# Reordering the small tiled matmuls of the gated-delta block: triangular-inverse off-diagonal blocks and the scan's state update

A Trainium2 kernel in Tile, reviewed for correctness before it was run.

## The reference

~~~python
import math
import numpy as np
import jax
import jax.numpy as jnp
from jax import lax
D_MODEL = 1024
BATCH = 1
SEQ = 256
DEPTH = 2
GRID_W = 64
CTX_LEN = 256
DN_HEADS = 4
DN_HEAD_DIM = 128
DN_WIDTH = DN_HEADS * DN_HEAD_DIM
DN_CONV = 3
DN_CHUNK = 64
SC_WIDTH = 512
SC_CONV = 3
NA_HEADS = 8
NA_HEAD_DIM = 64
NA_WIDTH = NA_HEADS * NA_HEAD_DIM
NA_WIN_R = 8
NA_WIN_C = 16
NA_QBLK_C = 16
NA_KBLK_C = 32
D_FF = 2816
FFN_CONV = 3
N_BRANCH = 3
ROPE_BASE = 10000.0
EPS = 1e-6
IN_SPLITS = (3 * DN_WIDTH, DN_WIDTH, 2 * DN_HEADS, 2 * DN_HEADS, 3 * SC_WIDTH, 3 * NA_WIDTH, N_BRANCH * D_MODEL)
N_IN = sum(IN_SPLITS)
kernel_name = 'hybrid_dit_gdn_shortconv_natten_convffn'
def rms_norm(x, g):
    x32 = x.astype(jnp.float32)
    y = x32 * lax.rsqrt(jnp.mean(x32 * x32, axis=-1, keepdims=True) + EPS)
    return (y * g.astype(jnp.float32)).astype(x.dtype)
def l2norm(x):
    x32 = x.astype(jnp.float32)
    return x32 * lax.rsqrt(jnp.sum(x32 * x32, axis=-1, keepdims=True) + EPS)
def dwconv(x, w):
    K = w.shape[0]
    T = x.shape[1]
    lo = (K - 1) // 2
    xp = jnp.pad(x, ((0, 0), (lo, K - 1 - lo), (0, 0)))
    out = xp[:, 0:T] * w[0]
    for i in range(1, K):
        out = out + xp[:, i:i + T] * w[i]
    return out
def split_cols(p):
    pts = np.cumsum(IN_SPLITS)[:-1].tolist()
    return jnp.split(p, pts, axis=-1)
def axial_rope(T, dim):
    t = jnp.arange(T, dtype=jnp.int32)
    rows = (t // GRID_W).astype(jnp.float32)
    cols = (t % GRID_W).astype(jnp.float32)
    nf = dim // 4
    inv = ROPE_BASE ** (-jnp.arange(nf, dtype=jnp.float32) / nf)
    ang = jnp.concatenate([rows[:, None] * inv, cols[:, None] * inv], axis=-1)
    return jnp.cos(ang), jnp.sin(ang)
def apply_rope(x, cos, sin):
    x1 = x[..., 0::2]
    x2 = x[..., 1::2]
    return jnp.stack([x1 * cos - x2 * sin, x1 * sin + x2 * cos], axis=-1).reshape(x.shape)
def chunk_gated_delta(q, k, v, g, beta, S0):
    B, H, T, dk = q.shape
    dv = v.shape[-1]
    C = DN_CHUNK
    N = T // C
    q = (q * dk ** -0.5).reshape(B, H, N, C, dk)
    k = k.reshape(B, H, N, C, dk)
    v = v.reshape(B, H, N, C, dv)
    beta = beta.reshape(B, H, N, C)
    gc = jnp.cumsum(g.reshape(B, H, N, C), axis=-1)
    tri_incl = jnp.tril(jnp.ones((C, C), dtype=bool))
    tri_strict = jnp.tril(jnp.ones((C, C), dtype=bool), -1)
    diff = gc[..., :, None] - gc[..., None, :]
    decay = jnp.where(tri_incl, jnp.exp(jnp.where(tri_incl, diff, 0.0)), 0.0)
    kk = jnp.einsum('bhncd,bhnsd->bhncs', k, k)
    lmat = jnp.where(tri_strict, beta[..., :, None] * kk * decay, 0.0) + jnp.eye(C, dtype=jnp.float32)
    u = lax.linalg.triangular_solve(lmat, v * beta[..., None], left_side=True, lower=True, unit_diagonal=True)
    w = lax.linalg.triangular_solve(lmat, k * (beta * jnp.exp(gc))[..., None], left_side=True, lower=True, unit_diagonal=True)
    qk = jnp.einsum('bhncd,bhnsd->bhncs', q, k) * decay
    q_dec = q * jnp.exp(gc)[..., None]
    k_dec = k * jnp.exp(gc[..., -1:] - gc)[..., None]
    g_last = jnp.exp(gc[..., -1])
    def step(S, inp):
        u_i, w_i, qk_i, qd_i, kd_i, gl_i = inp
        v_new = u_i - jnp.einsum('bhck,bhkv->bhcv', w_i, S)
        o_i = jnp.einsum('bhck,bhkv->bhcv', qd_i, S) + jnp.einsum('bhcs,bhsv->bhcv', qk_i, v_new)
        S = S * gl_i[..., None, None] + jnp.einsum('bhck,bhcv->bhkv', kd_i, v_new)
        return S, o_i
    to_scan = lambda t: jnp.moveaxis(t, 2, 0)
    S_fin, o = lax.scan(step, S0, (to_scan(u), to_scan(w), to_scan(qk), to_scan(q_dec), to_scan(k_dec), to_scan(g_last)))
    o = jnp.moveaxis(o, 0, 2).reshape(B, H, T, dv)
    return o, S_fin
def gdn_prepare(qkv, a, b, conv_w, a_log, dt_bias, rope):
    B, T, _ = qkv.shape
    qkv = jax.nn.silu(dwconv(qkv, conv_w)).astype(jnp.float32)
    q, k, v = jnp.split(qkv, 3, axis=-1)
    heads = lambda t: t.reshape(B, T, DN_HEADS, DN_HEAD_DIM).transpose(0, 2, 1, 3)
    q = l2norm(heads(q))
    k = l2norm(heads(k))
    v = heads(v)
    if rope is not None:
        q = apply_rope(q, *rope)
        k = apply_rope(k, *rope)
    a = a.astype(jnp.float32).reshape(B, T, 2, DN_HEADS).transpose(2, 0, 3, 1)
    b = b.astype(jnp.float32).reshape(B, T, 2, DN_HEADS).transpose(2, 0, 3, 1)
    g = -jnp.exp(a_log.astype(jnp.float32))[:, None, :, None] * jax.nn.softplus(a + dt_bias.astype(jnp.float32)[:, None, :, None])
    beta = jax.nn.sigmoid(b)
    return q, k, v, g, beta
def gdn_bidir(q, k, v, g, beta, S0f, S0b):
    o_f, S_f = chunk_gated_delta(q, k, v, g[0], beta[0], S0f)
    flip = lambda t: jnp.flip(t, axis=2)
    o_b, S_b = chunk_gated_delta(flip(q), flip(k), flip(v), flip(g[1]), flip(beta[1]), S0b)
    return o_f + flip(o_b), S_f, S_b
def gdn_output(o, z, norm_g):
    B, H, T, dv = o.shape
    o = o.transpose(0, 2, 1, 3)
    o = o * lax.rsqrt(jnp.mean(o * o, axis=-1, keepdims=True) + EPS) * norm_g.astype(jnp.float32)
    o = o * jax.nn.silu(z.astype(jnp.float32)).reshape(B, T, H, dv)
    return o.reshape(B, T, H * dv).astype(z.dtype)
def short_conv(sc_in, conv_w):
    bg, cg, hh = jnp.split(sc_in, 3, axis=-1)
    return bg * dwconv(cg * hh, conv_w)
def neighbourhood_attention(q, k, v, kc, vc, rpb):
    B, T, H, dh = q.shape
    rows = T // GRID_W
    wr = min(NA_WIN_R, rows)
    to_grid = lambda t: t.reshape(B, rows, GRID_W, H, dh).transpose(0, 3, 1, 2, 4)
    qg, kg, vg = to_grid(q), to_grid(k), to_grid(v)
    ncb = GRID_W // NA_QBLK_C
    qcol = np.arange(GRID_W).reshape(ncb, NA_QBLK_C)
    kstart = np.clip(np.arange(ncb) * NA_QBLK_C - NA_WIN_C // 2, 0, GRID_W - NA_KBLK_C)
    kcol = kstart[:, None] + np.arange(NA_KBLK_C)
    cstart = np.clip(qcol - NA_WIN_C // 2, 0, GRID_W - NA_WIN_C)
    col_ok = (kcol[:, None, :] >= cstart[..., None]) & (kcol[:, None, :] < cstart[..., None] + NA_WIN_C)
    col_idx = np.clip(kcol[:, None, :] - qcol[:, :, None] + NA_WIN_C - 1, 0, 2 * NA_WIN_C - 2)
    nl = wr * NA_KBLK_C
    mask = jnp.asarray(np.broadcast_to(col_ok[:, :, None, :], (ncb, NA_QBLK_C, wr, NA_KBLK_C)).reshape(ncb, NA_QBLK_C, nl))
    rpb_c = rpb[:, :, col_idx]
    scale = dh ** -0.5
    def row_block(r):
        rs = jnp.clip(r - wr // 2, 0, rows - wr)
        kr = lax.dynamic_slice_in_dim(kg, rs, wr, axis=2)[:, :, :, kcol]
        vr = lax.dynamic_slice_in_dim(vg, rs, wr, axis=2)[:, :, :, kcol]
        kr = kr.transpose(0, 1, 3, 2, 4, 5).reshape(B, H, ncb, nl, dh)
        vr = vr.transpose(0, 1, 3, 2, 4, 5).reshape(B, H, ncb, nl, dh)
        qr = lax.dynamic_index_in_dim(qg, r, axis=2, keepdims=False).reshape(B, H, ncb, NA_QBLK_C, dh)
        ridx = rs + jnp.arange(wr) - r + NA_WIN_R - 1
        bias = rpb_c[:, ridx].transpose(0, 2, 3, 1, 4).reshape(H, ncb, NA_QBLK_C, nl).astype(jnp.float32)
        s_loc = jnp.einsum('bhnqd,bhnkd->bhnqk', qr, kr).astype(jnp.float32) * scale + bias
        s_loc = jnp.where(mask, s_loc, -1e30)
        s_ctx = jnp.einsum('bhnqd,bhcd->bhnqc', qr, kc).astype(jnp.float32) * scale
        p = jax.nn.softmax(jnp.concatenate([s_loc, s_ctx], axis=-1), axis=-1).astype(v.dtype)
        o = jnp.einsum('bhnqk,bhnkd->bhnqd', p[..., :nl], vr) + jnp.einsum('bhnqc,bhcd->bhnqd', p[..., nl:], vc)
        return o.reshape(B, H, GRID_W, dh)
    o = lax.map(row_block, jnp.arange(rows))
    return o.transpose(1, 0, 3, 2, 4).reshape(B, T, H * dh)
def context_attention(qc, kc, vc):
    B, H, L, dh = qc.shape
    s = jnp.einsum('bhqd,bhkd->bhqk', qc, kc).astype(jnp.float32) * dh ** -0.5
    p = jax.nn.softmax(s, axis=-1).astype(vc.dtype)
    return jnp.einsum('bhqk,bhkd->bhqd', p, vc).transpose(0, 2, 1, 3).reshape(B, L, H * dh)
def merge(y_a, y_b, y_c, gates, w_pa, w_pb, w_pc, w_o):
    g_a, g_b, g_c = jnp.split(jax.nn.sigmoid(gates), N_BRANCH, axis=-1)
    return (g_a * (y_a @ w_pa) + g_b * (y_b @ w_pb) + g_c * (y_c @ w_pc)) @ w_o
def token_mixing(h, hc, w_in, dn_conv_w, dn_a_log, dn_dt_bias, dn_norm_g, sc_conv_w, na_rpb, w_pa, w_pb, w_pc, w_o, rope, need_ctx):
    B, T, _ = h.shape
    L = hc.shape[1]
    qkv, z, a, b, sc_in, na_in, gates = split_cols(h @ w_in)
    qkv_c, z_c, a_c, b_c, sc_in_c, na_in_c, gates_c = split_cols(hc @ w_in)
    cq, ck, cv, cg, cb = gdn_prepare(qkv_c, a_c, b_c, dn_conv_w, dn_a_log, dn_dt_bias, None)
    S0 = jnp.zeros((B, DN_HEADS, DN_HEAD_DIM, DN_HEAD_DIM), jnp.float32)
    o_c, S_f, S_b = gdn_bidir(cq, ck, cv, cg, cb, S0, S0)
    lq, lk, lv, lg, lb = gdn_prepare(qkv, a, b, dn_conv_w, dn_a_log, dn_dt_bias, rope)
    o_l, _, _ = gdn_bidir(lq, lk, lv, lg, lb, S_f, S_b)
    y_a = gdn_output(o_l, z, dn_norm_g)
    y_b = short_conv(sc_in, sc_conv_w)
    nq, nk, nv = [t.reshape(B, T, NA_HEADS, NA_HEAD_DIM) for t in jnp.split(na_in, 3, axis=-1)]
    nqc, nkc, nvc = [t.reshape(B, L, NA_HEADS, NA_HEAD_DIM).transpose(0, 2, 1, 3) for t in jnp.split(na_in_c, 3, axis=-1)]
    y_c = neighbourhood_attention(nq, nk, nv, nkc, nvc, na_rpb)
    y = merge(y_a, y_b, y_c, gates, w_pa, w_pb, w_pc, w_o)
    if not need_ctx:
        return y, None
    yc = merge(gdn_output(o_c, z_c, dn_norm_g), short_conv(sc_in_c, sc_conv_w), context_attention(nqc, nkc, nvc), gates_c, w_pa, w_pb, w_pc, w_o)
    return y, yc
def conv_ffn(h, w_up, conv_w, conv_b, w_down):
    u = dwconv(h @ w_up, conv_w) + conv_b
    a, b = jnp.split(u, 2, axis=-1)
    return (jax.nn.silu(a) * b) @ w_down
def setup_inputs(seed: int = 0) -> dict:
    key = jax.random.key(seed)
    ks = jax.random.split(key, 24)
    f32 = jnp.float32
    nrm = lambda k, shape, s: jax.random.normal(k, shape, f32) * s
    dt = jnp.exp(jax.random.uniform(ks[11], (DEPTH, 2, DN_HEADS), f32, math.log(1e-3), math.log(1e-1)))
    return {
        'x': nrm(ks[0], (BATCH, SEQ, D_MODEL), 1.0),
        'c': nrm(ks[1], (BATCH, D_MODEL), 1.0),
        'ctx': nrm(ks[2], (BATCH, CTX_LEN, D_MODEL), 1.0),
        'c_ctx': nrm(ks[3], (D_MODEL,), 1.0),
        'norm1_g': 1.0 + nrm(ks[4], (DEPTH, D_MODEL), 0.02),
        'norm2_g': 1.0 + nrm(ks[5], (DEPTH, D_MODEL), 0.02),
        'w_ada': nrm(ks[6], (DEPTH, D_MODEL, 6 * D_MODEL), 0.5 * D_MODEL ** -0.5),
        'b_ada': nrm(ks[7], (DEPTH, 6 * D_MODEL), 0.01),
        'w_in': nrm(ks[8], (DEPTH, D_MODEL, N_IN), D_MODEL ** -0.5),
        'dn_conv_w': nrm(ks[9], (DEPTH, DN_CONV, 3 * DN_WIDTH), DN_CONV ** -0.5),
        'dn_a_log': jnp.log(jax.random.uniform(ks[10], (DEPTH, 2, DN_HEADS), f32, 1.0, 16.0)),
        'dn_dt_bias': dt + jnp.log(-jnp.expm1(-dt)),
        'dn_norm_g': 1.0 + nrm(ks[12], (DEPTH, DN_HEAD_DIM), 0.02),
        'sc_conv_w': nrm(ks[13], (DEPTH, SC_CONV, SC_WIDTH), SC_CONV ** -0.5),
        'na_rpb': nrm(ks[14], (DEPTH, NA_HEADS, 2 * NA_WIN_R - 1, 2 * NA_WIN_C - 1), 0.1),
        'w_pa': nrm(ks[15], (DEPTH, DN_WIDTH, D_MODEL), DN_WIDTH ** -0.5),
        'w_pb': nrm(ks[16], (DEPTH, SC_WIDTH, D_MODEL), SC_WIDTH ** -0.5),
        'w_pc': nrm(ks[17], (DEPTH, NA_WIDTH, D_MODEL), NA_WIDTH ** -0.5),
        'w_o': nrm(ks[18], (DEPTH, D_MODEL, D_MODEL), D_MODEL ** -0.5),
        'w_up': nrm(ks[19], (DEPTH, D_MODEL, 2 * D_FF), D_MODEL ** -0.5),
        'ffn_conv_w': nrm(ks[20], (DEPTH, FFN_CONV, 2 * D_FF), FFN_CONV ** -0.5),
        'ffn_conv_b': nrm(ks[21], (DEPTH, 2 * D_FF), 0.01),
        'w_down': nrm(ks[22], (DEPTH, D_FF, D_MODEL), D_FF ** -0.5),
        'final_norm_g': 1.0 + nrm(ks[23], (D_MODEL,), 0.02),
    }
def reference(x, c, ctx, c_ctx, norm1_g, norm2_g, w_ada, b_ada, w_in, dn_conv_w, dn_a_log, dn_dt_bias, dn_norm_g, sc_conv_w, na_rpb, w_pa, w_pb, w_pc, w_o, w_up, ffn_conv_w, ffn_conv_b, w_down, final_norm_g):
    T = x.shape[1]
    rope = axial_rope(T, DN_HEAD_DIM)
    xc = ctx
    for l in range(DEPTH):
        need_ctx = l < DEPTH - 1
        mod = (jax.nn.silu(c) @ w_ada[l] + b_ada[l])[:, None, :]
        mod_c = jax.nn.silu(c_ctx) @ w_ada[l] + b_ada[l]
        sh1, sc1, gt1, sh2, sc2, gt2 = jnp.split(mod, 6, axis=-1)
        sh1c, sc1c, gt1c, sh2c, sc2c, gt2c = jnp.split(mod_c, 6, axis=-1)
        h = rms_norm(x, norm1_g[l]) * (1.0 + sc1) + sh1
        hc = rms_norm(xc, norm1_g[l]) * (1.0 + sc1c) + sh1c
        y, yc = token_mixing(h, hc, w_in[l], dn_conv_w[l], dn_a_log[l], dn_dt_bias[l], dn_norm_g[l], sc_conv_w[l], na_rpb[l], w_pa[l], w_pb[l], w_pc[l], w_o[l], rope, need_ctx)
        x = x + gt1 * y
        h2 = rms_norm(x, norm2_g[l]) * (1.0 + sc2) + sh2
        x = x + gt2 * conv_ffn(h2, w_up[l], ffn_conv_w[l], ffn_conv_b[l], w_down[l])
        if need_ctx:
            xc = xc + gt1c * yc
            h2c = rms_norm(xc, norm2_g[l]) * (1.0 + sc2c) + sh2c
            xc = xc + gt2c * conv_ffn(h2c, w_up[l], ffn_conv_w[l], ffn_conv_b[l], w_down[l])
    return rms_norm(x, final_norm_g)
_drawn_inputs = setup_inputs
def setup_inputs(seed=0):
    import zlib
    import numpy as np
    out = dict(_drawn_inputs(seed))
    spreads = {}
    factors = {'norm1_g': 4.775,
     'norm2_g': 19.992,
     'b_ada': 3.095,
     'dn_norm_g': 63.229,
     'na_rpb': 200.0,
     'ffn_conv_b': 42.687,
     'final_norm_g': 22.92}
    for name, (base, spread) in spreads.items():
        noise = np.random.default_rng([zlib.crc32(name.encode()), seed]).standard_normal(out[name].shape)
        drawn = base * np.exp(spread * noise) if base else spread * noise
        out[name] = jnp.asarray(drawn.astype(out[name].dtype))
    for name, factor in factors.items():
        out[name] = (out[name] * factor).astype(out[name].dtype)
    return out
~~~

## The kernel before

This version passed the check below.

Parts that the change does not touch are left out, as marked.

~~~python
from contextlib import ExitStack, nullcontext
import numpy as np
import concourse.bass as bass
import concourse.tile as tile
from concourse import mybir
from concourse._compat import with_exitstack
F32 = mybir.dt.float32
F32R = mybir.dt.float32r
AF = mybir.ActivationFunctionType
ALU = mybir.AluOpType
AX = mybir.AxisListType
PSUM = bass.MemoryType.PSUM
P = 128
D = 1024
KD = D // P
L = 2
T = 256
N2 = 2 * T
NH = 4
C = 64
NAH = 8
FT = 22
EPS = 1e-6
NEG = -1e30
_PAR = {}
# ... lines 26 to 30 left out
NPAR = _o
_CON = {}
# ... lines 33 to 37 left out
NCON = _o
TB = {"tmp": 3, "tg": 2}
WR, WS = 3, (3, 4)
YSP = (1, 0)
PRB = (3, 2)
NPX = 1
QW = (0, 0)
QX = 2
NT = (2, 2)
PINT = (1, 0)
TRK = (1, 1)
CUT = (((1, 1), (1, 1), (2, 1), (1, 2)), ((1, 1), (1, 1), (2, 2), (1, 1)))
GBK = (0,)
PRE = (12, 13, 14, 15, 20, 21)
ADT = (0, 32, 16, 32)
LOD = (12, 13, 14, 15, 20, 21, 22, 23, 16, 17, 18, 19) + tuple(range(24, 36))
LDT = (0, 10, 14, 0)
CTO, CTD = (2, 0), 1
NC0, NUP, HLE = 4, 2, 0
SQT, SQ0 = 4, 1
RQE, OTE, ATE, KDQ, KDC = (0, 0), 1, 0, 0, 0
BRO = (0, 1, 2)
SPIN = (0, 0)
FILL = ((3, 0, 0, 0), (0, 3, 2, 2))
UT = 0
QO = (0, 1)
LOE = ((0, 0, 3, 0), (4, 2, 3, 2))
PB = (3, 3, 2)
NQ, NK, NV, GK, GQ, GV, SCT, ZT, GT = 0, 4, 8, 12, 16, 20, 24, 36, 40
@with_exitstack
def trunk(ctx, tc, xin, cin, cbin, con, par, w_ad0, w_ada, w_in, w_ab, bias, w_p, w_o, w_up, w_dn, out, dbg=None):
    nc = tc.nc
    V, A, G, PE = nc.vector, nc.scalar, nc.gpsimd, nc.tensor
    RQ = [(V, G)[i] for i in RQE]
    st = ctx.enter_context(tc.tile_pool(name="st", bufs=1))
    wp = ctx.enter_context(tc.tile_pool(name="wp", bufs=2))
    pp = ctx.enter_context(tc.tile_pool(name="pp", bufs=PB[0], space=PSUM))
    pg = ctx.enter_context(tc.tile_pool(name="pg", bufs=PB[1], space=PSUM))
    pq = ctx.enter_context(tc.tile_pool(name="pq", bufs=PB[2], space=PSUM))
    cst = st.tile([P, NCON], F32, name="cst")
    G.dma_start(cst, con)
    pars = []
    for l in range(L):
        t = st.tile([P, NPAR], F32, name=f"par{l}")
# ... lines 82 to 93 left out
    dummy = st.tile([P, 1], F32, name="dummy")
    epsc = st.tile([P, 1], F32, name="epsc")
    V.memset(epsc, EPS)
    nAs = [st.tile([P, 8], F32, name=f"nA{l}") for l in range(L)]
# ... lines 98 to 100 left out
    def tmp(name, tag="tmp"):
        return wp.tile([P, 512], F32, tag=tag, bufs=TB[tag], name=name)
    def pbank(name):
        return pp.tile([P, 512], F32, tag="pp", name=name)
    def gbank(name):
        return pg.tile([P, 512], F32, tag="pg", name=name)
    def abank(name):
        return pq.tile([P, 512], F32, tag="pq", name=name)
    def wraw(src, n, name):
        t = wp.tile([P, 1024], F32, tag="wraw", bufs=WR, name=name)
        nc.sync.dma_start(t[:, :n], src)
        return t[:, :n]
    def araw(src):
        t = wp.tile([P, 1024], F32, tag="araw", bufs=2, name="araw")
# ... lines 115 to 136 left out
    def wsplit(src, k, m=128, pool=None, bufs=None, dst=None, lod_=None):
# ... lines 138 to 142 left out
        else:
            hi = pool.tile([P, 8, 128], F32R, tag="whi", bufs=bufs, name="whi")[:, :k, :m]
            lo = pool.tile([P, 8, 128], F32R, tag="wlo", bufs=bufs, name="wlo")[:, :k, :m]
# ... lines 146 to 150 left out
        E_ = G if lo_every[0] and lo_n[0] % lo_every[0] == 0 else V
# ... lines 152 to 169 left out
    ALLN, LAT = slice(0, N2), slice(T, N2)
    def left(name, l):
        return tc.tile_pool(name=f"{name}{l}", bufs=1, reuse_waits="tile")
    def right(name, l):
        return tc.tile_pool(name=f"{name}{l}", bufs=1, side="right", reuse_waits="tile")
    X0 = ExitStack()
    x = X0.enter_context(left("x0", 0)).tile([P, KD, N2], F32, name="x0")
    a0p = X0.enter_context(left("a0", 0))
    s0p = X0.enter_context(left("s0", 0))
    cc = a0p.tile([P, KD, 32], F32, name="cc")
    nc.sync.dma_start(cc, cin)
    A.activation(cc, cc, AF.Silu)
    mods = [st.tile([P, 2, 48], F32, name=f"mod{l}") for l in range(L)]
    def ada_first(q, pool):
        ps = abank("adaps")
        for k2 in range(4):
            r = pool.tile([P, 1024], F32, tag="a0", bufs=16, name="a0")
# ... lines 187 to 204 left out
    macc = st.tile([P, 2, 8], F32, name="macc")
# ... lines 206 to 224 left out
    OTB = (pbank, gbank, abank)[OTE]
    ATC, KDE, NAX = (A.copy, V.tensor_copy, G.tensor_copy)[ATE], (V, G)[KDQ], 1
# ... lines 227 to 270 left out
    def rstd_bc(stat, p):
        nt = (stat.parts[p].stop - stat.parts[p].start) // P
        sm = wp.tile([P, 16], F32, tag="nsm", bufs=1, name="nsm")
# ... lines 274 to 279 left out
    class Norm:
        def __init__(self, stat, x, l, gname, sc_idx, sh_idx, hh, hl):
            self.stat, self.x, self.l, self.hh, self.hl = stat, x, l, hh, hl
            self.gs, self.sc, self.sh = _PAR[gname][0], sc_idx * 8, sh_idx * 8
            self.mc = wp.tile([P, 2, 8], F32, tag="mcol", bufs=2, name="mcol")
# ... lines 285 to 316 left out
    hh = hp.tile([P, KD, N2], F32R, name="hh")
    hl = hp.tile([P, KD, N2], F32R, name="hl")
    stat = Stat(a0p.tile([P, N2], F32, name="sa"), ALLN)
    WX = ExitStack()
    for j in range(KD):
        stat.add(x, j)
    for l in range(L):
        last = l == L - 1
        NA_ = LAT if last else ALLN
        NW = NA_.stop - NA_.start
        N0 = NA_.start
        SQ = (1,) if last else (0, 1)
        ns = len(SQ)
        OW = slice(0, NW)
# ... lines 331 to 333 left out
        if l == 0:
            cb[:] = [wsp[0][0].tile([P, 2, D], F32, name="cb")]
# ... lines 336 to 340 left out
        def before(q):
# ... lines 342 to 352 left out
            if q == QW[l]:
                raw = wraw(w_ab[l].rearrange("p a b -> p (a b)"), KD * 16, "wr").rearrange("p (a b) -> p a b", b=16)
                A.copy(wab[:, :, 0:16], raw)
                V.tensor_tensor(wab[:, :, 16:32], raw, wab[:, :, 0:16].bitcast(F32), ALU.subtract)
                for i in range(NT[l]):
# ... lines 358 to 361 left out
        first = {}
        def pin(mm, on):
            if on and PINT[l]:
                tc.keep_in_program_order(mm)
        ends = {}
        def ab_chunk(k, n):
            mms = [(hh, 32), (hl, 16)]
            for i, (x_, w) in enumerate(mms if k == 0 else mms[::-1]):
                mm = PE.matmul(first["ab"][:w, n], wab[:, k, :w], x_[:, k, n], start=k == 0 and w == 32, stop=k == KD - 1 and w == 32)
                pin(mm, i == 0)
            return mm
        def mm3_chunk(t, k, n):
            hi, lo = pre[t]
            for i, (a, b) in enumerate(((hi, hh), (hi, hl), (lo, hh))):
                mm = PE.matmul(first[t][:, n], a[:, k, :], b[:, k, n], start=k == 0 and i == 0, stop=k == KD - 1 and i == 2)
                pin(mm, i == 0)
            return mm
        def after(j, p, n):
            if j < 2 * QW[l]:
                return
            if not first:
                first["ab"] = pbank("pab")
                for i in range(NT[l]):
                    first[GK + i] = (gbank if i in GBK else pbank)("prj")
            ts = ["ab"] + [GK + i for i in range(NT[l])]
            if TRK[l]:
# ... lines 388 to 393 left out
        if l == 0:
            norm = Norm(stat, x, l, "n1g", 1, 0, hh, hl)
        for p, n in enumerate(stat.parts):
            norm.rstd(p) if p not in norm.bc else None
            for j in range(KD):
# ... lines 399 to 408 left out
        def proj(ti, n, name="prj", bank=pbank):
# ... lines 410 to 412 left out
            ps = bank(name)
            mm3(ps[:, : n.stop - n.start], w, hh, hl, KD, n, True, True)
            return ps
        RX = ExitStack()
        rp = RX.enter_context(left("r", l))
        q_ = rp.tile([P, NH, NW], F32, name="q_")
        y_b = rp.tile([P, 4, NW], F32, name="y_b")
        ktok = rp.tile([P, 2, 2, NH, P], F32, name="ktok")
        KX = ExitStack()
        k_ = KX.enter_context(left("kx", l)).tile([P, NH, N2], F32, name="k_")
        GX = ExitStack()
        gv = GX.enter_context(left("gv", l))
        v_ = gv.tile([P, NH, N2], F32, name="v_")
        BX = ExitStack()
        gk = BX.enter_context(right("gk", l))
        SX = ExitStack()
        g1 = SX.enter_context(right("g1", l))
        vpr = g1.tile([P, 2, 2, NH, P], F32, name="vpr")
        cols = gk.tile([P, 736], F32, name="cols")
        oacc = gk.tile([P, ns, 2, NH, P], F32, name="oacc")
        attn = g1.tile([P, 2, ns, 2, NH, C], F32, name="attn")
        wts = [g1.tile([P, NH, P], F32, name=f"wt{o}") for o in range(2)]
        ats = [g1.tile([P, NH, P], F32, name=f"at{i}") for i in range(2)]
        for t in wts + ats:
            G.memset(t, 0.0)
        Tf = g1.tile([P, 2, 16, 32], F32, name="Tf")
        Zc = g1.tile([P, 16, 32], F32, name="Zc")
# ... lines 440 to 445 left out
        def gproj(ti, dst, ci, n):
            for i in range(4):
                ps = proj(ti + i, n, bank=gbank if ti == GK and i in GBK else pbank)
                dv = dst[:, i].rearrange("p (s t) -> p s t", t=T)
                conv3(dv, ps, lambda tap: pcol(l, "dnc", tap * 12 + ci + i), dv.shape[1])
# ... lines 451 to 460 left out
        def sumsq(src, name):
            w = src.shape[2]
            nseq = w // T
            pss = gbank("pss")
            for h in range(NH):
                sq = tmp("sqk", "tg")[:, :w]
                A.activation(sq, src[:, h, :], AF.Square)
                PE.matmul(pss[32 * h : 32 * h + 32, :w], sel, sq, start=True, stop=True)
            ssr = tmp("ssr", "tg")[:, :w]
            A.copy(ssr, pss[:, :w])
            pt = gbank("psst")
            for b in range(2 * nseq):
                PE.transpose(pt[:, b * 128 : (b + 1) * 128], ssr[:, b * 128 : (b + 1) * 128], ident)
# ... lines 474 to 485 left out
        abr = tmp("abr", "tg")[:32]
        A.copy(abr, pab[:32, :])
        pab_t = gbank("pabt")
        for b in range(4):
            PE.matmul(pab_t[:, b * 16 : (b + 1) * 16], abr[:, b * 128 : (b + 1) * 128], K("fold")[:32], start=True, stop=True)
        scr = tmp("scr", "tg")
        abc = scr[:, 0:64].rearrange("p (t o s b h) -> p t o s b h", t=2, o=2, s=2, b=2)
# ... lines 493 to 524 left out
        V.reciprocal(bv, bv)
        pgc = gbank("pgc")
        for o in range(2):
            g_o = gcol[:, o * 16 : (o + 1) * 16]
            PE.matmul(pgc[:, o * 16 : (o + 1) * 16], triI[o], g_o, start=True, stop=True)
            PE.matmul(pgc[:, 32 + o * 16 : 32 + (o + 1) * 16], triS[o], g_o, start=True, stop=True)
            PE.matmul(pgc[:, 64 + o * 32 : 96 + o * 32], halfc[:, o : o + 1].to_broadcast([P, P]), gcol, start=True, stop=True)
        ecn = col(128)
        A.activation(ecn, pgc[:, :128], AF.Exp)
# ... lines 534 to 541 left out
        PX = ExitStack()
        prx = PX.enter_context(right("prx", l))
        X = prx.tile([P, 2, 2, 2, NH, C], F32, name="X")
        E = prx.tile([P, 2, 2, 2, NH, C], F32, name="E")
        def gram(dst, si, s, p, rsrc, c0):
            pk = gbank("gram")
            t0 = s * T + p * P
            for h in range(NH):
                for hf in range(2):
                    a = 64 * hf
                    PE.matmul(pk[a : a + 64, h * 64 : (h + 1) * 64], k_[:, h, t0 + a : t0 + a + 64], rsrc[:, h, c0 + a : c0 + a + 64],
                              start=True, stop=True)
            gr = pk[:, :256].rearrange("p (h c) -> p h c", c=64)
            for o in range(2):
                V.tensor_tensor(dst[:, o, si, p], gr, E[:, o, s, p], ALU.mult)
        for s in range(2):
            for o in range(2):
# ... lines 559 to 561 left out
                G.tensor_tensor(gm, lb, g_os, ALU.mult)
                pe_ = gbank("pe")
                PE.matmul(pe_, triS[o], gm.rearrange("p m c -> p (m c)"), start=True, stop=True)
                ev = E[:, o, s].rearrange("p b h c -> p (b h) c")
                A.activation(ev, pe_.rearrange("p (m c) -> p m c", c=C), AF.Exp)
# ... lines 567 to 587 left out
        Bk = wp.tile([P, 1024], F32, tag="araw", bufs=2, name="Bk").rearrange("p (a b) -> p a b", b=32)
        tm = prb.tile([P, 256], F32, name="tm")
        Tl = prb.tile([P, 2, 16, 32], F32, name="Tl")
        ax = wp.tile([P, 1024], F32, tag="araw", bufs=2, name="ax").rearrange("p (x m c) -> p x m c", x=2, c=32)
        Tt, Yc = ax[:, 0], ax[:, 1]
        XL = Tl
        for o in range(2):
            for pb in range(4):
                fb = o if pb < 2 else 1 - o
                rs = slice(32 * pb, 32 * pb + 32)
                src = X[rs, o].rearrange("p s b h c -> p (s b h) c")[:, :, 32 * (pb % 2) : 32 * (pb % 2) + 32]
                if fb == 0:
                    V.transpose(XL[rs, fb], src)
                else:
                    A.copy(XL[rs, fb], src)
        V.transpose(Bk.rearrange("p r c -> p c r"), XL.rearrange("p f m c -> p c (f m)"))
        G.memset(Bk.rearrange("p a b -> p (a b)")[:, 0:1024:33], 1.0)
# ... lines 605 to 610 left out
        def totok(src, dst):
            for s in range(2):
                for p in range(2):
                    pt = gbank("tk")
                    for h in range(NH):
                        PE.transpose(pt[:, h * 128 : (h + 1) * 128], src[:, h, s * T + p * P : s * T + p * P + P], ident)
                    for hf in range(2):
                        rs = slice(64 * hf, 64 * hf + 64)
                        b = p if hf == 0 else 1 - p
                        A.copy(dst[rs, s, b].rearrange("p h d -> p (h d)"), pt[rs, :])
        totok(k_, ktok)
        A.activation(rinv, rinv, AF.Sqrt)
        rk = col(16)
        V.tensor_tensor(rk, rinv, r2k, ALU.mult)
        rk = paired(rk, 2)
        egr = col(32)
        V.tensor_tensor(o2(egr), o2(egc), rk.unsqueeze(1).to_broadcast([P, 2, 16]), ALU.mult)
        gproj(GV, v_, 8, ALLN)
        totok(v_, vpr)
        gproj(GQ, q_, 4, NA_)
        if QO[l]:
            rope(q_[:, :, T - N0 :], RQ[l])
        sqv = sumsq(q_, "q")
        if not QO[l]:
            rope(q_[:, :, T - N0 :], RQ[l])
        qe = col(8 * ns)
        V.tensor_scalar(qe, sqv, EPS, 128.0 * EPS, ALU.add, ALU.mult)
        qe = paired(qe, ns)
        for si, s in enumerate(SQ):
            for p in range(2):
                gram(attn, si, s, p, q_, s * T + p * P - N0)
        dump(f"q_{l}", q_)
        V.transpose(Tf[:, 0].rearrange("p m c -> p (m c)"), Tl[:, 0].rearrange("p m c -> p (m c)"))
        V.transpose(Tt.rearrange("p m c -> p (m c)"), Tl[:, 1].rearrange("p m c -> p (m c)"))
        V.tensor_copy(Tf[:, 1], Tl[:, 1])
        T_ = [Tf[:, 0], Tf[:, 1]]
        TT_ = [Tl[:, 0], Tt]
        combos = []
        for fb in range(2):
            for hf in range(2):
                o = fb if hf == 0 else 1 - fb
                ps_, pc_ = (2 * hf, 2 * hf + 1) if fb == 0 else (2 * hf + 1, 2 * hf)
                combos.append((fb, o, slice(32 * ps_, 32 * ps_ + 32), slice(32 * pc_, 32 * pc_ + 32), pc_ % 2))
        for fb, o, rs, rc, cp in combos:
            py = gbank("py")
            xo = X[rs, o].rearrange("p s b h c -> p (s b h) c")
            for m in range(16):
                PE.matmul(py[rc, m * 32 : m * 32 + 32], xo[:, m, 32 * cp : 32 * cp + 32], TT_[fb][rs, m], start=True, stop=True)
            A.copy(Yc[rc].rearrange("p m c -> p (m c)"), py[rc, :])
        for fb, o, rs, rc, cp in combos:
            pz = gbank("pz")
            for m in range(16):
                PE.matmul(pz[rs, m * 32 : m * 32 + 32], Yc[rc, m], T_[fb][rc, m], start=True, stop=True)
            A.copy(Zc[rs].rearrange("p m c -> p (m c)"), pz[rs, :])
        PX.close()
        GX.close()
        sc_ = SX.enter_context(right("sc", l))
        def short_conv():
            def fproj(ti):
                hi, lo = win(ti)
                ps = pbank("prj")
                for k in range(KD):
                    for i, (a, b) in enumerate(((hi, hh), (hi, hl), (lo, hh))):
                        mm = PE.matmul(ps[:, OW], a[:, k, :], b[:, k, NA_], start=k == 0 and i == 0, stop=k == KD - 1 and i == 2)
                        if in_scan[0]:
                            tc.keep_in_program_order(mm)
                        yield ps
            for i in range(4):
                cg = tmp("cg")
                for ps in fproj(SCT + 3 * i):
                    yield
                A.copy(cg[:, OW], ps[:, OW])
                for ps in fproj(SCT + 3 * i + 1):
                    yield
                uu = tmp("uu")
                V.tensor_tensor(uu[:, OW], ps[:, OW], cg[:, OW], ALU.mult)
                cv = tmp("cv")
                conv3(cv[:, OW].rearrange("p (s t) -> p s t", t=T), uu, lambda tap: pcol(l, "scc", tap * 4 + i), ns)
                for ps in fproj(SCT + 3 * i + 2):
                    yield
                V.tensor_tensor(y_b[:, i], ps[:, OW], cv[:, OW], ALU.mult)
        in_scan = [SPIN[l]]
        sc_gen = short_conv()
        def fill(n):
            for _ in range(n * FILL[l][3]):
                next(sc_gen, None)
        def mm(*a, **k):
            i_ = PE.matmul(*a, **k)
            if SPIN[l]:
                tc.keep_in_program_order(i_)
        def build(s, n):
            o, b = n % 2, (0, 1, 1, 0)[n]
            m0 = [(s * 2 + pn) * 4 for pn in (b, 1 - b)]
            c0 = ci_(o, s, b, 0)
            wt, atx, kd = wts[o], ats[n % 2], None
            for pb in range(4):
                fb = o if pb < 2 else 1 - o
                rs = slice(32 * pb, 32 * pb + 32)
                mr = slice(m0[pb // 2], m0[pb // 2] + 4)
                ri = rinv[rs, mr].unsqueeze(2).to_broadcast([32, 4, 32])
                V.tensor_tensor(wt[rs, :, 32 * pb : 32 * pb + 32], T_[fb][rs, mr, :], ri, ALU.mult)
                if (pb % 2 == 0) == (fb == 0):
                    cc_ = pb + 1 if pb % 2 == 0 else pb - 1
                    V.tensor_tensor(wt[rs, :, 32 * cc_ : 32 * cc_ + 32], Zc[rs, mr, :], ri, ALU.mult)
            if s in SQ:
                for k2 in range(2):
                    rs = slice(64 * k2, 64 * k2 + 64)
                    ATC(atx[rs, :, 64 * k2 : 64 * k2 + 64], attn[rs, o, SQ.index(s), b if k2 == 0 else 1 - b])
            if not (s == 1 and n == 3):
                kd = sc_.tile([P, NH, P], F32, tag="kd", bufs=2, name="kd")
                KDE.tensor_tensor(kd, ktok[:, s, b], esuf[:, c0 : c0 + 4].unsqueeze(2).to_broadcast([P, NH, P]), ALU.mult)
            return wt, atx, kd
        S = None
        built = build(0, 0)
# ... lines 725 to 728 left out
        for s in range(2):
            for n in range(4):
                o, b = n % 2, (0, 1, 1, 0)[n]
                hf = n % 2
                halves = (slice(64 * hf, 64 * hf + 64), slice(64 - 64 * hf, 128 - 64 * hf))
                chunks = (n, 3 - n)
                c0 = ci_(o, s, b, 0)
                want_o = s in SQ
                si = SQ.index(s) if want_o else None
                fin = s == 1 and n == 3
                wt, atx, kd = built
                if not fin:
                    Sn = sc_.tile([P, NH, 2, P], F32, tag="S", bufs=2, name="S")
                grp = [((2 * g, 2 * g + 1), slice(2 * g, 2 * g + 2)) for g in range(2)]
                col2 = lambda i, o_=0: slice(o_ + i * 128, o_ + (i + 1) * 128)
                pas, rrs = [], []
                for hs, gs in grp:
                    pa = gbank("pa")
                    pas.append(pa)
                    if S is None:
                        rrs.append(vpr[:, s, b, gs])
                        continue
                    if not fin:
                        for d in range(2):
                            gl = egl[halves[d].start // 64][:, c0 + hs[0] : c0 + hs[0] + 2].unsqueeze(2).to_broadcast([P, 2, P])
                            G.tensor_tensor(Sn[:, gs, d], S[:, gs, d], gl, ALU.mult)
                    rr = sc_.tile([P, 2, P], F32, tag="rr", bufs=2, name="rr")
                    rrs.append(rr)
                    for i, h in enumerate(hs):
                        for d in range(2):
                            t0 = s * T + chunks[d] * C
                            mm(pa[halves[d], col2(i)], k_[:, h, t0 : t0 + C], S[:, h, d], start=True, stop=True)
                        V.scalar_tensor_tensor(rr[:, i], pa[:, col2(i)], egr[:, c0 + h : c0 + h + 1], vpr[:, s, b, h], ALU.mult, ALU.subtract)
                fill(FILL[l][0])
                vns = []
                for (hs, gs), pa, rr in zip(grp, pas, rrs):
                    vn = sc_.tile([P, 2, P], F32, tag="vn", bufs=2, name="vn")
                    vns.append(vn)
                    for i, h in enumerate(hs):
                        mm(pa[:, col2(i, 256)], wt[:, h], rr[:, i], start=True, stop=True)
                        sc1 = (br2p if S is None else nbr2p)[:, c0 + h : c0 + h + 1]
                        A.activation(vn[:, i], pa[:, col2(i, 256)], AF.Copy, scale=sc1)
                run_late()
                if not fin:
                    built = build(s + (n == 3), (n + 1) % 4)
                if want_o:
                    pos = []
                    for hs, gs in grp:
                        po = abank("po2")
                        pos.append(po)
                        if S is not None:
                            ot = oacc[:, si, b, gs] if n < 2 else sc_.tile([P, 2, P], F32, tag="ot", bufs=2, name="ot")
                            for i, h in enumerate(hs):
                                for d in range(2):
                                    t0 = s * T + chunks[d] * C - N0
                                    mm(po[halves[d], col2(i)], q_[:, h, t0 : t0 + C], S[:, h, d], start=True, stop=True)
                                A.activation(ot[:, i], po[:, col2(i)], AF.Copy, scale=egc[:, c0 + h : c0 + h + 1])
                            pos[-1] = (po, ot)
                        else:
                            pos[-1] = (po, None)
                fill(FILL[l][1] if want_o and S is not None else FILL[l][2])
                if not fin:
                    for (hs, gs), vn in zip(grp, vns):
                        for d in range(2):
                            pS = gbank("pS")
                            for i, h in enumerate(hs):
                                mm(pS[:, col2(i)], kd[halves[d], h], vn[halves[d], i], start=True, stop=True)
                            psv_ = pS[:, 0:256].rearrange("p (h c) -> p h c", c=128)
                            if S is None:
                                V.tensor_copy(Sn[:, gs, d], psv_)
                            else:
                                V.tensor_tensor(Sn[:, gs, d], Sn[:, gs, d], psv_, ALU.add)
                if want_o:
                    for (hs, gs), vn, (po, ot) in zip(grp, vns, pos):
                        ov = oacc[:, si, b, gs]
                        for i, h in enumerate(hs):
                            mm(po[:, col2(i, 256)], atx[:, h], vn[:, i], start=True, stop=True)
                        def add_out(ov=ov, po=po, ot=ot, first=S is None, n=n):
                            pov = po[:, 256:].rearrange("p (h d) -> p h d", d=128)
                            if first:
                                V.tensor_copy(ov, pov)
                            else:
                                V.tensor_tensor(ov, ov, pov, ALU.add)
                                if n >= 2:
                                    G.tensor_tensor(ov, ov, ot, ALU.add)
                        late.append(add_out)
                else:
                    fill(FILL[l][2])
                if not fin:
                    S = Sn
        run_late()
        in_scan[0] = 0
        dump(f"oacc{l}", oacc)
        SX.close()
        lo_every[0], cuts[0] = LOE[l][1], CUT[l][1]
        for _ in sc_gen:
            pass
        dump(f"y_b{l}", y_b)
        sz = k_[:, :, OW]
        for i in range(4):
            ps = proj(ZT + i, NA_)
            A.activation(sz[:, i], ps[:, OW], AF.Silu)
        y_a = q_
        osm = col(8 * ns)
        for si, s in enumerate(SQ):
            for b in range(2):
                sq = tmp("osq", "tg")
# ... lines 836 to 857 left out
        MX = ExitStack()
# ... lines 859 to 862 left out
        if last:
            yp_ = MX.enter_context(right("yp", l))
            yt = lambda name, pool: pool.tile([P, 4, NW], F32R, name=name)
# ... lines 866 to 868 left out
        with left("at", l) as at:
            for i in range(4):
# ... lines 871 to 874 left out
                bt = at.tile([P, 2, 6, 64], F32, tag="bt", bufs=1, name="bt")
                G.dma_start(bt.rearrange("p a b c -> p (a b c)"), bias[l, i])
                kk = at.tile([P, 2, N2], F32R, tag="kk", bufs=2, name="kk")
                qh = at.tile([P, 2, NW], F32R, tag="qh", bufs=2, name="qh")
                ql = at.tile([P, 2, NW], F32R, tag="ql", bufs=2, name="ql")
                ps = proj(NK + i, ALLN)
                hb = [slice(0, 64), slice(64, 128)]
                for hs in range(2):
                    A.copy(kk[hb[hs], hs], ps[hb[hs]])
                for hs in range(2):
                    V.tensor_tensor(kk[hb[1 - hs], hs], ps[hb[hs]], kk[hb[hs], hs].bitcast(F32), ALU.subtract)
                ps = proj(NQ + i, NA_)
                for hs in range(2):
                    for r in (hs, 1 - hs):
                        A.activation(qh[hb[r], hs], ps[hb[hs], :NW], AF.Copy, scale=0.125)
                for hs in range(2):
                    for r in (hs, 1 - hs):
                        V.scalar_tensor_tensor(ql[hb[r], hs], ps[hb[hs], :NW], 0.125, qh[hb[hs], hs].bitcast(F32), ALU.mult, ALU.subtract)
                if i % 2 == 0:
                    vh = at.tile([P, 2, KD, P], F32R, tag="vh", bufs=1, name="vh")
                    vl = at.tile([P, 2, KD, P], F32R, tag="vl", bufs=1, name="vl")
                    vst = [wp.tile([P, 2, 4, P], F32R, tag="araw", bufs=2, name="vst") for _ in range(2)]
                    for a in range(2):
                        win(NV + i + a, dst=(vh[:, a], vl[:, a]))
                    for b in range(4):
# ... lines 900 to 905 left out
                        pv, vs = ps[:, : 2 * P].rearrange("p (h d) -> p h d", d=64), vst[b // 2][:, b % 2]
                        A.copy(vs[:, :, 0:64], pv)
                        V.tensor_tensor(vs[:, :, 64:P], pv, vs[:, :, 0:64].bitcast(F32), ALU.subtract)
                for si, s in enumerate(SQ):
                    nkt = 4 if s == 1 else 2
                    nk = nkt * P
                    for hs in range(2):
                        ph = at.tile([P, 4, 2, P], F32R, tag="ph", bufs=2, name="ph")
                        plo = at.tile([P, 4, 2, P], F32R, tag="plo", bufs=2, name="plo")
                        for t in range(2):
                            pl = gbank("pl")
                            q0 = si * T + t * P
                            PE.matmul(pl[:, :nk], qh[:, hs, q0 : q0 + P], kk[:, hs, 0:nk], start=True, stop=False)
                            PE.matmul(pl[:, :nk], ql[:, hs, q0 : q0 + P], kk[:, hs, 0:nk], start=False, stop=True)
                            pr = at.tile([P, 512], F32, tag="pr", bufs=PRB[l], name="pr")
                            sm = at.tile([P, 8], F32, tag="asm", bufs=4, name="asm")
                            V.tensor_reduce(sm[:, 2 - s : 3 - s], pl[:, 0:T], AX.X, ALU.max, negate=True)
                            if s == 1:
                                sl = 2 - 2 * t
                                V.tensor_tensor_reduce(pr[:, T:], pl[:, T:], bt[:, hs, sl : sl + 4, :].rearrange("p a b -> p (a b)"), -1.0, sm[:, 1:2],
                                                       ALU.add, ALU.min, accum_out=sm[:, 2:3])
                                A.activation(pr[:, T:], pr[:, T:], AF.Exp, scale=-1.0, bias=sm[:, 2:3], accum_out=sm[:, 3:4])
# ... lines 928 to 935 left out
                            pv = ptp[:, :nk].rearrange("p (b q) -> p b q", q=P)
                            A.copy(ph[:, :nkt, t], pv)
                            V.tensor_tensor(plo[:, :nkt, t], pv, ph[:, :nkt, t].bitcast(F32), ALU.subtract)
                        po = abank("po")
                        for b in range(nkt):
                            v = vst[b // 2][:, b % 2, i % 2 * 2 + hs]
                            for a in (ph, plo):
                                PE.matmul(po[:, :T], v, a[:, b].rearrange("p t q -> p (t q)"), start=b == 0 and a is ph, stop=b == nkt - 1 and a is plo)
                        ol = tmp("ol", "tg")[0:64, :T]
                        A.copy(ol, po[64:P, :T])
                        V.tensor_tensor(y_c[hb[hs], i, si * T : (si + 1) * T], po[0:64, :T], ol, ALU.add)
            dump(f"y_c{l}", y_c)
        lo_every[0], cuts[0] = LOE[l][3], CUT[l][3]
# ... lines 949 to 953 left out
        else:
            yp_ = MX.enter_context(right("yp", l))
            for br in BRO:
                yhl[br] = tuple((ylp if br == 0 and n == "l" else yp_).tile([P, 4, NW], F32R, name=f"y{n}{br}") for n in "hl")
        mp = MX.enter_context(right("mg", l))
        mh = mp.tile([P, KD, NW], F32R, name="mh")
        ml = mp.tile([P, KD, NW], F32R, name="ml")
        for j in range(KD):
            acc = tmp("acc")
            for bi, br in enumerate(BRO):
                ps = proj(GT + 3 * j + br, NA_)
                gt = tmp("gt", "tg")[:, OW]
                A.activation(gt, ps[:, OW], AF.Sigmoid)
                w = wsplit(w_p[l, j, br], 4)
                if j == 0 and (not last or br == 2 or YSP[br] > 3):
                    ysplit(br)
                py = gbank("pyp")
                mm3(py[:, OW], w, yhl[br][0], yhl[br][1], 4, OW, True, True)
                if bi == 0:
                    V.tensor_tensor(acc[:, OW], py[:, OW], gt, ALU.mult)
                else:
                    V.tensor_tensor(gt, py[:, OW], gt, ALU.mult)
                    V.tensor_tensor(acc[:, OW], acc[:, OW], gt, ALU.add)
                if l == 0:
# ... lines 978 to 981 left out
        if l == 0:
            x = ctx.enter_context(left("x", 0)).tile([P, KD, N2], F32, name="x")
# ... lines 984 to 990 left out
        def last_tiles(js, mms, gi, norm):
            banks = {j: pbank("pcut") for j in js}
            for p, n in enumerate(norm.stat.parts):
                with tc.issue_after(end.ins) if p else nullcontext():
                    for j in js:
# ... lines 996 to 1006 left out
        SA = ExitStack()
        cut = CTO[l]
        stat = Stat(SA.enter_context(left("sa", l)).tile([P, NW], F32, name="sa"), NA_, cut or None)
        norm = Norm(stat, x, l, "n2g", 4, 3, hh, hl)
        for j in range(KD - cut):
            w = wsplit(w_o[l, j], KD)
            ps = pbank("pwo")
            mm3(ps[:, OW], w, mh, ml, KD, OW, True, True)
            residual(ps, j, 2, NA_)
            stat.add(x, j)
        if cut:
            ws = {j: wsplit(w_o[l, j], KD) for j in range(KD - cut, KD)}
            last_tiles(list(ws), lambda ps, j, n: mm3(ps[:, n.start - N0 : n.stop - N0], ws[j], mh, ml, KD,
                                                      slice(n.start - N0, n.stop - N0), True, True), 2, norm)
        else:
            norm.rstd(0)
# ... lines 1023 to 1025 left out
        with right("f", l) as fp:
            fh = fp.tile([P, FT, NW], F32R, name="fh")
            fl = fp.tile([P, FT, NW], F32R, name="fl")
            ups = {}
            def up(i, ab):
                w = wsplit(w_up[l, i, ab], KD)
                ps = pbank("pup") if ab == 0 else gbank("pup2")
                return w, ps
            for p, n in enumerate(stat.parts):
                for j in range(0 if p else norm.done, KD):
                    if j % 2 == 0 and not cut:
# ... lines 1037 to 1040 left out
                for t in ((0, 0), (0, 1), (1, 0), (1, 1))[:NUP]:
# ... lines 1042 to 1044 left out
                    with tc.issue_after(ups[t, 0].ins) if p else nullcontext():
                        ups[t, 0] = mm3(ps[:, n.start - N0 : n.stop - N0], w, hh, hl, KD, n, True, True)
            for i in range(FT):
                uv = []
                for ab in range(2):
                    if (i, ab) in ups:
                        ps = ups[i, ab][1]
                    else:
                        w, ps = up(i, ab)
                        mm3(ps[:, OW], w, hh, hl, KD, NA_, True, True)
                    u = fp.tile([P, NW], F32, tag="u", bufs=6, name="u") if l == 1 else tmp("u", "tg" if ab == UT else "tmp")
                    ti = ab * FT + i
# ... lines 1057 to 1065 left out
            stat = Stat((fp.tile([P, NW], F32, tag="u", bufs=6, name="sa") if l == 1 else tmp("sa", "tg")), NA_, cut or None)
# ... lines 1067 to 1069 left out
            def dmm(ps, j, n, w):
                nw = slice(n.start - N0, n.stop - N0)
                for (k0, kn), w in zip(dks, dsplit(j) if w is None else w):
                    mm = mm3(ps[:, nw], w, fh[:, k0 : k0 + kn], fl[:, k0 : k0 + kn], kn, nw, k0 == 0, k0 == 16)
                return mm
            for j in range(KD):
                if j == KD - 1 and cut:
# ... lines 1077 to 1197 left out
_ORDER = ["xin", "cin", "cbin", "con", "par", "w_ad0", "w_ada", "w_in", "w_ab", "bias", "w_p", "w_o", "w_up", "w_dn"]
def kernel(**inputs):
# ... lines 1200 to 1203 left out
    args = [nc.dram_tensor(n, arrays[n].shape, F32, kind="ExternalInput").ap() for n in _ORDER]
    o = nc.dram_tensor("yout", (P, KD, T), F32, kind="ExternalOutput").ap()
# ... lines 1206 to 1211 left out
~~~

## The change

The inverse's off-diagonal step runs 64 32×32 matmuls per product, formerly as four separate groups with a bank and an evacuation each. The change puts the four groups into one PSUM bank, one per 32-partition quadrant, and interleaves them so that consecutive matmuls use different row and column tiles of the PE array. One 128-partition ScalarE copy then replaces four 32-partition copies. In the scan, the two 64-row halves of the state update are interleaved in the same way, each half keeping its own bank.

~~~diff
--- before.py
+++ after.py
@@ -650,19 +650,19 @@
             for hf in range(2):
                 o = fb if hf == 0 else 1 - fb
                 ps_, pc_ = (2 * hf, 2 * hf + 1) if fb == 0 else (2 * hf + 1, 2 * hf)
                 combos.append((fb, o, slice(32 * ps_, 32 * ps_ + 32), slice(32 * pc_, 32 * pc_ + 32), pc_ % 2))
-        for fb, o, rs, rc, cp in combos:
-            py = gbank("py")
-            xo = X[rs, o].rearrange("p s b h c -> p (s b h) c")
-            for m in range(16):
+        py = gbank("py")
+        for m in range(16):
+            for fb, o, rs, rc, cp in combos:
+                xo = X[rs, o].rearrange("p s b h c -> p (s b h) c")
                 PE.matmul(py[rc, m * 32 : m * 32 + 32], xo[:, m, 32 * cp : 32 * cp + 32], TT_[fb][rs, m], start=True, stop=True)
-            A.copy(Yc[rc].rearrange("p m c -> p (m c)"), py[rc, :])
-        for fb, o, rs, rc, cp in combos:
-            pz = gbank("pz")
-            for m in range(16):
+        A.copy(Yc.rearrange("p m c -> p (m c)"), py)
+        pz = gbank("pz")
+        for m in range(16):
+            for fb, o, rs, rc, cp in combos:
                 PE.matmul(pz[rs, m * 32 : m * 32 + 32], Yc[rc, m], T_[fb][rc, m], start=True, stop=True)
-            A.copy(Zc[rs].rearrange("p m c -> p (m c)"), pz[rs, :])
+        A.copy(Zc.rearrange("p m c -> p (m c)"), pz)
         PX.close()
         GX.close()
         sc_ = SX.enter_context(right("sc", l))
         def short_conv():
@@ -788,12 +788,13 @@
                             pos[-1] = (po, None)
                 fill(FILL[l][1] if want_o and S is not None else FILL[l][2])
                 if not fin:
                     for (hs, gs), vn in zip(grp, vns):
-                        for d in range(2):
-                            pS = gbank("pS")
-                            for i, h in enumerate(hs):
-                                mm(pS[:, col2(i)], kd[halves[d], h], vn[halves[d], i], start=True, stop=True)
+                        pSs = [gbank("pS") for d in range(2)]
+                        for i, h in enumerate(hs):
+                            for d in range(2):
+                                mm(pSs[d][:, col2(i)], kd[halves[d], h], vn[halves[d], i], start=True, stop=True)
+                        for d, pS in enumerate(pSs):
                             psv_ = pS[:, 0:256].rearrange("p (h c) -> p h c", c=128)
                             if S is None:
                                 V.tensor_copy(Sn[:, gs, d], psv_)
                             else:
~~~

## The check

The check is the build for the chip, then a run in the instruction-level simulator with its race detector on. The run must end, and the outputs must be finite and agree with the reference within bounds. The ways it can end:

A. it passes
B. a data race: two accesses to the same memory (SBUF, PSUM or DRAM) that nothing orders, a PSUM bank conflict among them
C. a semaphore race: a wait that different increments can meet, or an increment or clear that is not ordered with a wait and can change what the wait sees
D. deadlock or hang: instructions wait on each other for ever, whether the build finds the cycle, the simulator stops, or the run times out
E. NaN or inf turns up in an output or on the way
F. wrong values: finite, but they differ from the reference by more than the check allows
G. a read of memory that was never written or still holds another tile's data, or an access out of bounds
H. the build refuses the kernel: no space, an operand or instruction that the hardware rules do not allow, or a check of the builder such as low-precision accumulation
I. the chip stops the program with an error

## The review, before the run

**1. One bank for four groups (`py`, `pz`).** This is the place that deserves the least trust.
- From `combos`, the pairs (row tile `ps_`, column tile `pc_`) are (0,1), (2,3), (1,0), (3,2). Both coordinates run over 0..3 exactly once.
- For `py`, the stationary and moving operands start at `rs` and the output at `rc`. For `pz` the roles swap.
- So four consecutive matmuls use four row tiles and four disjoint output quadrants of one bank.
- The Trainium skill's PSUM page reports a collision for two TensorE writes from different row tiles into the same bank and quadrant. It quotes a stricter vendor sentence that speaks of the whole bank.
- By quadrant there is no pair here: each quadrant is written by one row tile only. A checker that applies the whole-bank sentence could object, and that is the main residual risk.

**2. Start flags in the shared bank.** Every matmul has `start=True, stop=True`, so nothing accumulates. A start clears written-bits, not data, within its bank and quadrants. The 16 column blocks of a quadrant already had this pattern before. `pss` in `sumsq` already fills four quadrants of one bank with separate starts and then reads it whole.

**3. Coverage of the wide copies.** `A.copy(Yc.rearrange(...), py)` reads 128×512.
- The writes cover quadrants 1, 3, 0, 2 and columns `m * 32` to `m * 32 + 32` for m = 0..15, which is all 512.
- `pz` likewise covers quadrants 0, 2, 1, 3.
- No unwritten byte is read.
- `Yc` is `ax[:, 1]`, 16×32 contiguous, and `Zc` is `[P, 16, 32]`. Both flatten to `[128, 512]`, matching the bank.

**4. Ordering around `Yc` and `Zc`.** All `py` matmuls precede the copy in code, and all `pz` matmuls follow it. Tile tracks PE→ACT on `py`, ACT→PE on `Yc`, PE→ACT on `pz`, and ACT→VectorE on `Zc` in `build`. `Tt` is the other half of `ax` and is not touched by the copy. `PX.close()` still follows the last read of `X`.

**5. Values.** Operands of each (combo, m) product are unchanged: `xo[:, m, 32 * cp : ...]` with `TT_[fb][rs, m]`, then `Yc[rc, m]` with `T_[fb][rc, m]`. `xo` is recomputed inside the inner loop with the right `rs` and `o`. Only issue order differs, so the results are the same numbers.

**6. Scan state update (`pSs`).** `pSs[d][:, col2(i)]` uses rows `halves[d]`, 64 each, and writes all 128 partitions. The two halves would meet in every quadrant if they shared a bank, but each has its own `gbank`. Both matmuls of a bank come from one row tile and write disjoint columns 0–127 and 128–255. Only `pS[:, 0:256]` is read, and it is fully written. `for d, pS in enumerate(pSs)` pairs the bank with the right `Sn[:, gs, d]`.

**7. Slots in `pg`, three banks (`PB[1]` = 3).**
- First writes per step run pa0, pa1, pS00, pS01, pS10, pS11, then the next step's pa0.
- At most two `pS` banks are open together.
- With pa0 and pa1 held, pS00 takes the third slot and pS01 waits for pa0. That slot is freed by the `vn` activations, which come earlier and need no later bank.
- pS10 and pS11 wait for pa1 and for VectorE's updates from group 0, also earlier.
- The next pa0 cannot overtake pS01 within the tag.
- `fill` draws from `pp` and `po2` from `pq`, so there is no cross-pool cycle. `SPIN` is (0, 0), so no scan matmul is pinned.
- `py` and `pz` now take two slots instead of eight.

**8. Other lifetimes.** `kd`, `vn`, `rr` and `S`, with two buffers each, keep the same readers. The final step still skips the state update through `if not fin`. Passing a whole tile as an operand has precedent in `PE.matmul(pe_, ...)`. Everything touched is F32, and GpSimd gains no PSUM operand. Semaphores are all generated by Tile; the change adds none by hand.

Chances: A 88%, B 5%, C 0.5%, D 2%, E 0.5%, F 1.5%, G 1%, H 1%, I 0.5%.

Forecast: A.

## The result

The version passed the check. It also gave the right result on a Trainium2 chip.

## Which parts matter

Each of these was run through the same check:

- the change without its part at lines 654 to 664 (from `for fb, o, rs, rc, cp in combos:`) of the kernel before: passed the check
- the change without its part at lines 792 to 795 (from `for d in range(2):`) of the kernel before: passed the check

## Why

The version passed, and it also passed with either part left out. Each reordering therefore passes the check alone, and neither needs the other to pass. The runs do not say which of the reasons below was needed. Those come from the code.

**The shared bank in the inverse.** `combos` gives the pairs (`ps_`, `pc_`) as (0,1), (2,3), (1,0), (3,2).
- For `py`, the operands sit on row tile `ps_` and the output on quadrant `pc_`. For `pz` the two swap.
- Each list is a permutation of 0..3. Each quadrant of the bank is written from one row tile only, and no two combos write the same bytes.
- The Trainium skill's PSUM page measures the collision of two TensorE writes at bank × quadrant, for different row tiles. No such pair exists here. The page also quotes a stricter vendor sentence, that different row tiles cannot access the same bank at the same time. `py` and `pz` do not follow that sentence, and the page prints no measurement of two row tiles in different quadrants of one bank.
- A repeated `rc` would have broken this twice. Two row tiles would meet in one quadrant, the later start overwriting the earlier product, and another quadrant would stay unwritten under the wide copy.

**The wide copies.** `A.copy(Yc.rearrange("p m c -> p (m c)"), py)` now reads all 128 partitions. Four quadrants times sixteen 32-column blocks make 128 × 512, so every byte read was written. The old copies read one quadrant each and needed less. A combo left out of the loop would have been harmless to the other copies before; now the single copy would read unwritten PSUM.

**Start flags.** Every matmul in both products is `start=True, stop=True`. A start clears written-bits over its bank and quadrants but leaves the data, and no later matmul adds to it. Had any product been accumulated over two matmuls, a start for another `m` in the same quadrant between them would have lost the first partial sum.

**Order between the steps.** All `py` matmuls come before the copy into `Yc`, and all `pz` matmuls after it. The accesses go through tracked tiles, so Tile places the waits PE to ScalarE and back. Operands of each (combo, m) product are as before, so the numbers do not change.

**The state update.** `mm(pSs[d][:, col2(i)], kd[halves[d], h], vn[halves[d], i], start=True, stop=True)` contracts 64 rows and writes all four quadrants.
- The two `d` halves are different row tiles and are now issued back to back.
- `pSs = [gbank("pS") for d in range(2)]` keeps them in separate banks.
- The tempting slip is one bank with the second half at columns 256 to 511. The columns would fit, but two row tiles would meet in every quadrant.

**Slots.** The interleaving puts the first write of `pSs[1]`, which takes its slot, before the second matmul of `pSs[0]` in code order. In code order the holder's remaining write comes after the waiter's first write. With a single bank in `pg`, matmuls held to that order would deadlock. `SPIN` is (0, 0), so the scan's matmuls are not pinned and the scheduler may issue the holder's second matmul first; that case was not run.
- `PB[1]` is 3. When a step reaches the update, `pa` for both groups may hold two slots and the first `pS` takes the third.
- The second waits for the first `pa`. Its last readers are the `vn` activations, which come earlier in the code and need no later bank.
- Group 1's banks wait for the other `pa` and for VectorE's group-0 updates, also earlier.
- `fill` draws from `pp` and `po2` from `pq`, so in the lines shown nothing outside closes a cycle.

**Not settled.** None of the slips named here was run. The runs do not show whether the simulator's checks would report a collision between two TensorE row tiles, so the pass alone does not prove the quadrant argument. No timing is shown.

## On a chip

This version gave the right result on a Trainium2 chip, so no question of its values is left from that run. A simulator pass alone would have left open whether writes from different row tiles into different quadrants of one bank collide on silicon. The Trainium skill's PSUM page says that the hardware does not arbitrate colliding accesses. The code keeps row tiles apart by separate quadrants in `py` and `pz` and by separate banks in `pSs`.

## The review in hindsight

The forecast was right. The deciding step was "each quadrant is written by one row tile only", worked out from the four pairs in `combos`. The count of 128 × 512 written elements under the wide copies then closed the unwritten-read question. The residual risk it kept, a checker using a whole-bank rule, did not come about.

One statement in the slot count is loose: "At most two `pS` banks are open together." Group 0's two banks can still await VectorE while group 1's first bank takes the slot of the second `pa`, so three `pS` tiles can hold slots at once. The conclusion stands, because every slot waited for is released by work earlier in the code. The review also did not say that, in code order, the second bank is now first written before the first is complete, which was not so before the change.

## What to carry to other kernels

When small matmuls are interleaved over tiles of the PE array, list the row tile and the output quadrant of each and check that no two row tiles write one quadrant of one bank; where they must, give each its own bank. The vendor's sentence is stricter and keeps different row tiles out of one bank at the same time; for sharing a bank by quadrant between row tiles, this case offers one passing chip run. When several narrow evacuations become one wide copy, count that the writes cover every partition and column it reads. When two accumulators are opened before either is finished, count the pool's slots again with every other holder at that point. Interleaving groups that share a bank and quadrant is safe for the written-bits only while no product spans several matmuls or the starts are arranged for it.
